# A change to a kernel

A Trainium2 kernel in raw Bass. Each change is traced through the code before it is run; then its result is given, and at the end why.

## The inputs

From the reference program:

~~~python
D_MODEL = 1024
BATCH = 1
SEQ = 512
DEPTH = 1
D_FF = 2816
ROPE_THETA = 10000.0
NORM_EPS = 1e-6
Q_BLOCK = 128
H_A = 8
Q_LORA = 384
KV_LORA = 256
D_NOPE = 64
D_ROPE_A = 32
D_V_A = 64
H_IDX = 8
D_IDX = 32
TOPK_MAX = 256
DIL_PAIRS = ((128, 1), (512, 4), (2048, 16))
N_GROUPS_B = 3
H_B = 4
D_HEAD_B = 64
N_MOD = 9
COLS = (Q_LORA, KV_LORA, D_ROPE_A, D_IDX, H_IDX, 3 * N_GROUPS_B * H_B * D_HEAD_B, 2 * D_MODEL)
D_IN = sum(COLS)
WIDTH_A = H_A * D_V_A
WIDTH_B = H_B * D_HEAD_B
CHUNK = 64
HG_HEADS = 8
HG_DK = 128
HG_DV = D_MODEL // HG_HEADS
HG_KW = HG_HEADS * HG_DK
HG_VW = HG_HEADS * HG_DV
FOX_HEADS = 8
FOX_DH = 128
FOX_W = FOX_HEADS * FOX_DH
MEM_LEN = 256
MEM_HEADS = 4
MEM_DH = D_MODEL // MEM_HEADS
N_BRANCH = 2
EPS = 1e-6
IN_SPLITS = [HG_KW, HG_KW, HG_VW, HG_VW, FOX_W, FOX_W, FOX_W, FOX_HEADS, N_BRANCH * D_MODEL]
IN_COLS = sum(IN_SPLITS)
IN_OFFSETS = list(np.cumsum(IN_SPLITS)[:-1])
_drawn_inputs = setup_inputs
def setup_inputs(seed=0):
    out = dict(first_inputs(seed))
    for name, value in second_inputs(seed + 1).items():
        if name != "x":
            out[name + "_2"] = value
    return out
def setup_inputs(seed=0):
    import zlib
    import numpy as np
    out = dict(_drawn_inputs(seed))
    spreads = {}
    factors = {'g_pre_ffn1': 2.804,
     'g_post_ffn1': 3.782,
     'g_pre_ffn2': 4.129,
     'g_post_ffn2': 5.679,
     'b_gate_2': 8.0,
     'ffn2_pre_g_2': 3.133,
     'ffn2_post_g_2': 4.302}
    for name, (base, spread) in spreads.items():
        noise = np.random.default_rng([zlib.crc32(name.encode()), seed]).standard_normal(out[name].shape)
        drawn = base * np.exp(spread * noise) if base else spread * noise
        out[name] = __import__('jax').numpy.asarray(drawn.astype(out[name].dtype))
    for name, factor in factors.items():
        out[name] = (out[name] * factor).astype(out[name].dtype)
    return out
~~~

## The kernel

This version passes the check below. Parts that the changes do not touch are left out, as marked.

~~~python
import math
from dataclasses import dataclass
import concourse.bass as bass
import numpy as np
from concourse import mybir
F32 = mybir.dt.float32
F32R = mybir.dt.float32r
I32 = mybir.dt.int32
U32 = mybir.dt.uint32
ALU = mybir.AluOpType
ACT = mybir.ActivationFunctionType
AX = mybir.AxisListType
P = 128
S = 512
D = 1024
FF = 2816
DB = D // P
FB = FF // P
TT = S // P
CH = 2048
# ... lines 21 to 28 left out
BY_DVE = 6
# ... lines 30 to 32 left out
H_A, H_IDX, H_B, HG, FOX, MEM_H, MEM = 8, 8, 4, 8, 8, 4, 256
class Signal:
    def __init__(self, nc, name, known):
        self.sem, self.n, self.at, self.known = nc.alloc_semaphore("s_" + name), 0, {}, known
    def of(self, stage):
        return Stage(self, stage)
    def up(self, *key, by=1):
        assert key not in self.at, key
        self.n += by
        self.at[key] = self.n
        return self.sem, by
# ... lines 44 to 48 left out
    def up(self, *key, by=1):
        return self.whole.up(self.stage, *key, by=by)
# ... lines 51 to 94 left out
    at, n = {}, 0
    for name, a in c.items():
        at[name] = n
        n += a.shape[1]
    return np.concatenate([a.astype(f32) for a in c.values()], 1), at
CONSTS, CONST_AT = constants()
def build(nc, io, known):
    pe, act, dve, pool, sp = nc.tensor, nc.scalar, nc.vector, nc.gpsimd, nc.sync
    book = {}
    def signal(name):
        book[name] = Signal(nc, name, known.get(name))
        return book[name]
    def sb(name, shape, dt, kb):
        return nc.alloc_sbuf_tensor_at(name, shape, dt, offset=512 + int(round(kb * 1024)))
# ... lines 109 to 111 left out
    AHI = sb("AHI", [P, DB, S], F32R, 64)
    ALO = sb("ALO", [P, DB, S], F32R, 80)
    ONES = sb("ONES", [P, P], F32, 96)
    IDENT = sb("IDENT", [P, P], F32, 96.5)
# ... lines 116 to 123 left out
    R = 104
    PS = nc.alloc_psum_tensor("PS", [P, 8, S], F32)
# ... lines 126 to 134 left out
    freed, count = {}, {"fed": 0, "taken": 0}
    def feed():
        n = count["fed"]
        if n == n_chunks:
            return
        count["fed"] += 1
        act.wait_ge(loaded[n % SLOTS], 16 * (n // SLOTS + 1))
        act.activation(WHI[:, n % SLOTS], RAW[:, n % SLOTS], ACT.Copy).then_inc(*w_high.up(n))
    def take():
        n = count["taken"]
        count["taken"] += 1
        pe.wait_ge(*w_low(n))
        return n, n % SLOTS
# ... lines 148 to 159 left out
    A = [(AHI[:, k], ALO[:, k]) for k in range(DB)]
    def three(out, slot, cols, x, first, last):
        hi, lo = x
        pe.matmul(out, WHI[:, slot, cols], hi, start=first, stop=False)
        pe.matmul(out, WHI[:, slot, cols], lo, start=False, stop=False)
        return pe.matmul(out, WLO[:, slot, cols], hi, start=False, stop=last)
    def linear(out, slot, at, step, rhs, width=P):
# ... lines 167 to 221 left out
    def residual(r, order, gain, SQ, between=(None, None), then=None, fill=None):
# ... lines 223 to 270 left out
        def on_dve():
# ... lines 272 to 281 left out
            def part(d):
# ... lines 283 to 290 left out
            def add(d):
# ... lines 292 to 323 left out
    MWF, MW = sb("MWF", [P, M_FIRST, D], F32, R), sb("MW", [P, MBLK, D], F32, R + 99)
# ... lines 325 to 342 left out
    def mod_first_weigh(n):
        b0, nb = GROUPS[n]
        part = [MWF[:, b0:b0 + nb, k * P:(k + 1) * P] for k in range(BY_DVE)]
# ... lines 346 to 351 left out
    def mod_weigh(n):
        part = [MW[:, :, k * P:(k + 1) * P] for k in range(DB)]
# ... lines 354 to 430 left out
    g_mm, u_mm, sg, tz, z_sum, z_hi, z_lo = (signal(n) for n in ("g_mm", "u_mm", "sg", "tz", "z_sum", "z_hi", "z_lo"))
# ... lines 432 to 434 left out
    def ffn(k, s, r, gain, before=None, then=None):
# ... lines 436 to 584 left out
    def gated_sum(m, rhs_a, rhs_b, SG, TZ, ZH, ZL, bias, first=None, ready_a=None):
# ... lines 586 to 602 left out
        def on_act():
# ... lines 604 to 606 left out
            for i in range(DB):
                for f in range(2):
                    act.wait_ge(*g_mm(m, i, f))
                    if i:
                        act.wait_ge(*tz(m, i - 1, f))
                    act.activation(SG[:, f], PS[:, f], ACT.Sigmoid, bias=bias(f, i)).then_inc(*sg.up(m, i, f))
                    feed()
                act.wait_ge(*z_sum(m, i))
                act.activation(ZH[:, i], TZ[:, 0], ACT.Copy).then_inc(*z_hi.up(m, i))
        def on_dve():
            if first:
                first[2]()
            for i in range(DB):
                for f in range(2):
                    dve.wait_ge(*sg(m, i, f))
                    dve.wait_ge(*u_mm(m, i, 1 - f))
                    if i and f == 0:
                        dve.wait_ge(*z_lo(m, i - 1))
                    dve.tensor_tensor(TZ[:, f], PS[:, 2 + f], SG[:, f], ALU.mult).then_inc(*tz.up(m, i, f))
                dve.wait_ge(*tz(m, i, 1))
                dve.tensor_tensor(TZ[:, 0], TZ[:, 0], TZ[:, 1], ALU.add).then_inc(*z_sum.up(m, i))
                dve.wait_ge(*z_hi(m, i))
                dve.tensor_tensor(ZL[:, i], TZ[:, 0], ZH[:, i].bitcast(F32), ALU.subtract).then_inc(*z_lo.up(m, i))
# ... lines 630 to 632 left out
    def square_linear(r, rhs, ready, mid=None, pairs=range(4), m=None):
        if m is not None:
            for f in range(2):
                pe.wait_ge(*sg(m, DB - 1, f))
        for c in pairs:
            n, slot = take()
            if c == 0:
                for q, x in enumerate(rhs):
                    pe.wait_ge(*ready(q))
                    for f in range(2):
                        at = q * 2 * P + f * P
                        y = three(PS[:, f], slot, slice(at, at + P), x, q == 0, q == len(rhs) - 1)
                        if q == len(rhs) - 1:
                            y.then_inc(*y_mm.up(r, f))
                freed[n] = y_mm(r, 1)
                continue
            for f in range(2):
                linear(PS[:, 2 * c + f], slot, f * P, 2 * P, rhs).then_inc(*y_mm.up(r, 2 * c + f))
            freed[n] = y_mm(r, 2 * c + 1)
            if c == 1 and mid:
                mid()
# ... lines 654 to 657 left out
    def mixer1():
        CQH, CQL = (sb(n, [P, 3, S], F32R, R + at) for n, at in (("CQH", 0), ("CQL", 6)))
        CKH, CKL = (sb(n, [P, 2, S], F32R, R + at) for n, at in (("CKH", 12), ("CKL", 16)))
        QKB = sb("QKB", [P, 12, S], F32, R + 20)
        VB = sb("VB", [P, 4, 768], F32, R + 44)
# ... lines 663 to 666 left out
        WID = sb("WID", [P, TT, H_IDX], F32, R + 65.5625)
# ... lines 668 to 673 left out
        WORK = sb("WORK", [P, 9 * P], F32, R + 84)
# ... lines 675 to 693 left out
        vb_mm, vb_copy, iq_mm, iq_copy, rot_mm, rot_a, rot_b, rot_out = (signal(n) for n in (
# ... lines 695 to 706 left out
        def rotated(key, bank, w, rhs, n=P):
            pe.matmul(PS[0:n, bank], w, rhs, start=True, stop=True).then_inc(*rot_mm.up(key))
        def rotate(key, x, bank, cos, sin, out, rows=slice(0, P)):
# ... lines 710 to 713 left out
            dve.tensor_tensor(T1[rows, :], x[rows, :], cos[rows, :], ALU.mult).then_inc(*rot_a.up(key))
            dve.tensor_tensor(T2[rows, :], PS[rows, bank], sin[rows, :], ALU.mult).then_inc(*rot_b.up(key))
            dve.wait_ge(*rot_a(key))
            dve.wait_ge(*rot_b(key))
            dve.tensor_tensor(out, T1[rows, :], T2[rows, :], ALU.add).then_inc(*rot_out.up(key))
# ... lines 719 to 726 left out
        def copy_vb(c, r, bank):
            act.wait_ge(*vb_mm(c, r))
            act.activation(VB[:, r, c * 256:(c + 1) * 256], PS[:, bank, 0:256], ACT.Copy).then_inc(*vb_copy.up(c, r))
        def on_pe():
# ... lines 731 to 755 left out
            pe.wait_ge(*vb_copy(0, 0))
            project_vb(0, 2, slot, 5)
            pe.wait_ge(*vb_copy(0, 1))
# ... lines 759 to 773 left out
            pe.wait_ge(*vb_copy(0, 2))
            rotated("ki", 5, ROT_KI, MISC[:, :])
            pe.wait_ge(*vb_copy(0, 3))
# ... lines 777 to 784 left out
            for u, (h, i) in enumerate(INDEXED):
                n, rows = (i + 1) * P, slice(32 * (h % 4), 32 * (h % 4) + 32)
# ... lines 787 to 790 left out
            for j in range(6):
                n, slot = take()
                for f in range(2):
# ... lines 794 to 802 left out
                    linear(PS[:, 4 + b % 4], slot, f * P, 2 * P, A).then_inc(*qkb_mm.up(b))
# ... lines 804 to 815 left out
        def on_act():
            act.wait_ge(*a_lo(1, DB - 1))
            act.dma_start(POSI[:, :], io["positions"]).then_inc(*in_pos.up(by=16))
            for dst, name in ((INV, "inv"), (ROTQ, "rot_q")):
                c = CONST_AT[name]
                act.dma_start(dst[:, :], io["consts"][:, c:c + dst.shape[-1]]).then_inc(*in_pick.up(name, by=16))
            for j, name in enumerate(("rot32", "rot64", "pick_ki", "rot_ki", "pick_kr", "rot_kr")):
                c = CONST_AT[name]
                act.dma_start(PICK[:, j], io["consts"][:, c:c + P]) \
                    .then_inc(*(in_pick.up(by=16) if j == 5 else in_pick.up(name, by=16)))
# ... lines 826 to 832 left out
            act.activation(MISC[:, :], PS[:, 5], ACT.Copy).then_inc(*misc.up())
# ... lines 834 to 845 left out
            for b in range(5):
                hi, d = ((CQH, b) if b < 3 else (CKH, b - 3))
                act.wait_ge(*lora_t(b))
                act.activation(hi[:, d], XT[:, b % 2], ACT.Copy).then_inc(*lora_hi.up(b))
# ... lines 850 to 852 left out
            for f in range(2):
                act.wait_ge(*iq_mm(f))
                act.wait_ge(*lora_lo(4 - f))
                act.activation(XT[:, f], PS[:, f], ACT.Copy).then_inc(*iq_copy.up(f))
# ... lines 857 to 867 left out
            for j in range(6):
                for f in range(2):
                    b = 2 * j + f
                    act.wait_ge(*qkb_mm(b))
                    act.activation(QKB[:, b], PS[:, 4 + b % 4], ACT.Copy).then_inc(*qkb_copy.up(b))
                feed()
        def on_dve():
# ... lines 875 to 878 left out
            for j in range(2):
                dve.tensor_scalar(ANG[:, :], PS[:, 7], INV[:, j:j + 1], None, ALU.mult).then_inc(*angle.up(j))
                dve.wait_ge(*angle(j))
                for n, shift in enumerate((0.0, 0.25)):
# ... lines 883 to 890 left out
                    for c, part in enumerate(TURN):
                        dve.scalar_tensor_tensor(out=REST[:, n], in0=TURNF[:, :], scalar=-part, in1=src,
                                                 op0=ALU.mult, op1=ALU.add).then_inc(*angle.up(j, n, c))
# ... lines 894 to 913 left out
            for b in range(5):
# ... lines 915 to 918 left out
                dve.tensor_tensor(lo[:, d], XT[:, b % 2], hi[:, d].bitcast(F32), ALU.subtract).then_inc(*lora_lo.up(b))
# ... lines 920 to 925 left out
            for u, (h, i) in enumerate(INDEXED):
                n, dst, w = (i + 1) * P, WORK[:, tile_cols(i)], WID[:, i, h:h + 1]
                dve.wait_ge(*isc_relu(u))
                if h == 0:
                    dve.tensor_scalar(dst, RL[:, u % 2, 0:n], w, None, ALU.mult).then_inc(*work.up(u))
                else:
                    dve.wait_ge(*work(u - 3))
                    dve.scalar_tensor_tensor(out=dst, in0=RL[:, u % 2, 0:n], scalar=w, in1=dst,
                                             op0=ALU.mult, op1=ALU.add).then_inc(*work.up(u))
            for i in range(1, TT):
                diag = WORK[:, tile_cols(i)][:, i * P:(i + 1) * P]
                dve.wait_ge(*work(len(INDEXED) - TT + i))
                dve.tensor_tensor(diag, diag, CAUSAL[:, :], ALU.add).then_inc(*top.up(i, "diag"))
# ... lines 939 to 955 left out
            m.then_inc(*kr_set.up())
            for b in range(12):
                dve.wait_ge(*qkb_copy(b))
                rotate(("qkb", b), QKB[:, b], b % 2, COS32, SIN32, QKB[:, b])
        on_pe()
        on_act()
        on_dve()
        VP = [sb("VP", [P, TT, P], F32, R + 75), sb("VP2", [P, TT, P], F32, 102)]
        SM = sb("SM", [P, 2, 10 * P], F32, R + 77)
# ... lines 965 to 970 stand in the diff
        def scores_of(f, i):
            bank, at = ((0, 3 * P), (1, 0), (0, 0), (2, 0))[i]
            return PS[:, 3 * f + bank, at:at + (i + 1) * P]
        def bank_of(i):
            return i or 2
        def heads_on_pe():
            chunks = {}
            def project_q(p, f):
                if f == 0:
                    chunks["heads"] = take()
                n, slot = chunks["heads"]
                if p >= 2:
                    pe.wait_ge(*vb_copy(1 + (p - 2) // 2, p % 2 * 2 + f))
                elif p:
                    pe.wait_ge(*rot_b(("q", 0, f)))
                elif f == 0:
# ... lines 987 to 1011 left out
            def values_b(p):
# ... lines 1013 to 1016 left out
                for f in range(2):
                    if p < NP - 1:
                        pe.wait_ge(*rot_b(("q", p + 1, f)))
                    else:
                        pe.wait_ge(*vb_copy(c, f))
# ... lines 1022 to 1024 left out
            def weigh(p):
                pe.wait_ge(*kr_set())
                pe.wait_ge(*k_copy(p, 1))
                for f in range(2):
# ... lines 1029 to 1033 left out
                    elif f == 0:
                        pe.wait_ge(*oa_lo(p - 1))
# ... lines 1036 to 1076 left out
        def heads_on_act():
            act.preload_act_table_set("exp_and_others")
            def copy_q(p):
                for f in range(2):
# ... lines 1081 to 1085 left out
                    act.activation(XT[0:D_QK, f], PS[0:D_QK, 6 + f], ACT.Copy).then_inc(*q_copy.up(p, f))
            def copy_k(p):
# ... lines 1088 to 1092 left out
                for f in range(2):
                    act.activation(KF[0:NOPE, f], PS[f * NOPE:(f + 1) * NOPE, 6], ACT.Copy).then_inc(*k_copy.up(p, f))
# ... lines 1095 to 1106 left out
            def copy_turned(p, f):
# ... lines 1108 to 1111 left out
                for i in ORDER:
                    act.wait_ge(*turn_mm(p, f, bank_of(i)))
                    act.activation(PT[:, 0:i + 1, i * P:(i + 1) * P],
                                   scores_of(f, i).rearrange("p (j q) -> p j q", q=P), ACT.Copy) \
# ... lines 1116 to 1119 left out
            feed()
            for p in range(NP):
                more = p < NP - 1
# ... lines 1123 to 1127 left out
                if more:
                    copy_k(p + 1)
                copy_turned(p, 1)
                if more:
                    copy_v(p + 1)
                act.wait_ge(*oa_mm(p, 1))
                act.activation(OAH[:, p], PS[:, 0], ACT.Copy).then_inc(*oa_hi.up(p))
                if more:
                    feed()
                for f in range(2):
# ... lines 1138 to 1143 stand in the diff
                    dve.wait_ge(*q_copy(p, f))
                    if p:
                        dve.wait_ge(*at_mm(p - 1, f, ORDER[-1]))
                    rotate(("q", p, f), XT[:, f], 6 + f, COSQ, SINQ, QF[0:D_QK, f], rows=slice(0, D_QK))
            def weigh(p, f):
                st = STAT[:, 32 * f:32 * f + 32]
                if p:
                    dve.wait_ge(*turn_mm(p - 1, f, ORDER[-1]))
                for i in ORDER:
                    n, c = (i + 1) * P, AT[i]
                    dve.wait_ge(*at_mm(p, f, bank_of(i)))
                    dve.memset(st[:, 12 + i:13 + i], 0.0)
                    dve.tensor_tensor_reduce(SM[:, f, c:c + n], scores_of(f, i), SEL[:, c:c + n],
                                             -D_QK ** -0.5, 3e38, ALU.add, ALU.min, st[:, i:i + 1]) \
# ... lines 1158 to 1164 left out
            for i in range(1, TT):
                dve.wait_ge(*sel(i))
            turn_q(0)
            for p in range(NP):
                weigh(p, 0)
                weigh(p, 1)
                dve.wait_ge(*oa_hi(p))
                dve.tensor_tensor(OAL[:, p], PS[:, 0], OAH[:, p].bitcast(F32), ALU.subtract).then_inc(*oa_lo.up(p))
                if p < NP - 1:
                    turn_q(p + 1)
# ... lines 1175 to 1216 stand in the diff
                pe.wait_ge(*ptb_copy(n, 1))
                if hp == 1 and r == 0 and f == 0:
                    pe.wait_ge(*ob_lo(0))
# ... lines 1220 to 1240 stand in the diff
                    st = STAT[:, 32 * u:32 * u + 32]
                    act.wait_ge(*b_low(n, 1))
                    act.activation(SMB[:, u], SMB[:, u], ACT.Exp, bias=st[:, 1:2], scale=-1.0, accum_out=st[:, 2:3]) \
                        .then_inc(*b_exp.up(n))
                if 0 < n <= NU:
                    m, u = n - 1, (n - 1) % 2
# ... lines 1247 to 1260 stand in the diff
                if n < NU:
                    (hp, r, f), u = UNITS[n], n % 2
                    st = STAT[:, 32 * u:32 * u + 32]
# ... lines 1264 to 1274 stand in the diff
                    dve.reciprocal(st[:, 3:4], st[:, 2:3]).then_inc(*b_inv.up(n))
                    dve.wait_ge(*b_inv(n))
                    dve.tensor_scalar(SMB[:, u], SMB[:, u], st[:, 3:4], None, ALU.mult).then_inc(*b_p.up(n))
                if n - 2 in (7, 15):
# ... lines 1279 to 1299 stand in the diff
            return sb(name, shape, dt, R + kb)
        OBH, OBL, OAR = at("OBH2", [P, DB, S], 0, F32R), at("OBL2", [P, DB, S], 16, F32R), at("OAR", [P, HG, S], 32)
        FQ, FK, FV = at("FQ", [P, S], 48), at("FK", [P, S], 50), at("FV", [P, TT, P], 52)
        MASKC, NEGC, PICKH = at("MASKC", [P, 10 * P], 54), at("NEGC", [P, S], 59), at("PICKH", [P, P], 61)
        LEVELS, RESET = at("LEVELS", [P, 8, P], 61.5), at("RESET", [P, S], 65.5)
        XC = [at("XC0", [P, 2, S], 67.5), at("XC1", [P, 2, S], 71.5)]
        SIG = [at("SIG0", [P, 2, S], 75.5), at("SIG1", [P, 2, S], 79.5)]
        XG, FVF, SIGG = at("XG", [P, S], 83.5), at("FVF", [P, S], 83.5), at("SIGG", [P, S], 85.5)
        B, E = at("B", [P, S], 87.5), at("E", [P, 2, S], 89.5)
# ... lines 1309 to 1313 left out
        in_bias, in_levels = signal("in_bias"), signal("in_levels")
        qf_mm, fb_mm, fdec, fdec_act, bound, bound_exp, masks_set = (signal(n) for n in (
            "qf_mm", "fb_mm", "fdec", "fdec_act", "bound", "bound_exp", "masks_set"))
        xc, ig_mm, sig_step, sig, qh, fg, kk, lf, b_scan, ks_sub, ks_exp, ks, dec_exp, qs_exp, qs = (
            signal(n) for n in ("xc", "ig_mm", "sig_step", "sig", "qh", "fg", "kk", "lf", "b_scan", "ks_sub", "ks_exp",
                                "ks", "dec_exp", "qs_exp", "qs"))
        e_sub, e_exp, e_mul, pair_mm, kept = (signal(n) for n in ("e_sub", "e_exp", "e_mul", "pair_mm", "kept"))
        ks_turn, kst, i_copy, xg, i_turn, itm, st_mm, state, gs, o_mm, o_sq, oar, ssqo = (signal(n) for n in (
            "ks_turn", "kst", "i_copy", "xg", "i_turn", "itm", "st_mm", "state", "gs", "o_mm", "o_sq", "oar", "ssqo"))
        fvf_copy, fv_turn, pick = (signal(n) for n in ("fvf_copy", "fv_turn", "pick"))
        fqk_mm, fqk_copy, fv_mm, fv_copy = (x.of("fox") for x in (q_mm, q_copy, v_mm, v_copy))
        hg_sum, hg_ln, hg_rin, to_gain, oa_hi, oa_lo = (x.of("hgrn") for x in (y_sum, y_ln, rin_y, scaled, a_hi, a_lo))
# ... lines 1326 to 1338 left out
        def on_pe():
# ... lines 1340 to 1397 left out
            for f in range(2):
                linear(PS[:, 5 + f], slot, f * P, 2 * P, A).then_inc(*fqk_mm.up(0, f))
            freed[n] = fqk_mm(0, 1)
            n, slot = take()
            linear(PS[:, 3], slot, D, P, A).then_inc(*fb_mm.up())
            linear(PS[:, 7], slot, 0, P, A).then_inc(*fv_mm.up(0))
            freed[n] = fv_mm(0)
            turn_values(0)
            for h in range(HG):
# ... lines 1407 to 1410 left out
                linear(PS[:, 0], slot, 0, 2 * P, A).then_inc(*ig_mm.up(h, 0))
                level(h, 1)
                scores(h)
                if h:
                    pe.wait_ge(*state(h - 1, TT - 2))
# ... lines 1416 to 1421 left out
                linear(PS[:, 1], slot, P, 2 * P, A).then_inc(*ig_mm.up(h, 1))
# ... lines 1423 to 1430 left out
                if more:
                    n, slot = take()
                    linear(PS[:, 0], slot, 0, 2 * P, A).then_inc(*qf_mm.up(h + 1, 0))
# ... lines 1434 to 1439 left out
                if more:
                    pe.wait_ge(*xg(h))
                    linear(PS[:, 1], slot, P, 2 * P, A).then_inc(*qf_mm.up(h + 1, 1))
# ... lines 1443 to 1445 left out
                if more:
                    n, slot = take()
                    pe.wait_ge(*f_pt(h, 2))
                    linear(PS[:, 6], slot, 0, P, A).then_inc(*fv_mm.up(h + 1))
# ... lines 1450 to 1452 left out
                if more:
                    n, slot = take()
                    pe.wait_ge(*xc(h + 1))
                    linear(PS[:, 0], slot, 0, 2 * P, A).then_inc(*fqk_mm.up(h + 1, 0))
# ... lines 1457 to 1470 left out
                pe.wait_ge(*state(h, TT - 2))
# ... lines 1472 to 1478 left out
        def on_act():
            act.wait_ge(*a_lo(4, DB - 1))
            act.dma_start(FBIAS[0:FOX, :], io["fox_bias"]).then_inc(*in_bias.up(by=16))
            for dst, name, ev in ((RESET[:, :], "reset", in_levels.up("reset", by=16)),
                                  (LEVELS[:, :, :].rearrange("p a b -> p (a b)"), "levels", in_levels.up(by=16))):
                c = CONST_AT[name]
                act.dma_start(dst, io["consts"][:, c:c + dst.shape[-1]]).then_inc(*ev)
# ... lines 1486 to 1492 left out
            def gates_of(h):
                act.wait_ge(*xc(h))
                if h >= 2:
                    act.wait_ge(*pair_mm(h - 2, 7))
                sigmoid(("qf", h), SIG[h % 2][:, :, :], XC[h % 2][:, :, :])
# ... lines 1498 to 1500 left out
            def copy_qk(h, f):
# ... lines 1502 to 1504 left out
                act.activation((FQ, FK)[f][:, :], PS[:, f if h else 5 + f], ACT.Copy).then_inc(*fqk_copy.up(h, f))
            def copy_v(h):
# ... lines 1507 to 1510 left out
                act.activation(FVF[:, :], PS[:, 6 if h else 7], ACT.Copy).then_inc(*fvf_copy.up(h))
# ... lines 1512 to 1535 left out
            for h in range(HG):
# ... lines 1537 to 1551 left out
                act.activation(IFM[:, :], PS[:, 0], ACT.Copy).then_inc(*i_copy.up(h))
# ... lines 1553 to 1563 left out
                act.activation(ITM[:, :, :], PS[:, 4].rearrange("p (c t) -> p c t", t=P), ACT.Copy).then_inc(*itm.up(h))
# ... lines 1565 to 1582 left out
                act.activation(OBH[:, h], PS[:, 5], ACT.Copy).then_inc(*fo_hi.up(h))
# ... lines 1584 to 1590 left out
        def on_dve():
# ... lines 1592 to 1597 left out
            def keys(h):
# ... lines 1599 to 1601 left out
                dve.tensor_scalar(x[:, 1], s[:, 1], OML[:, h:h + 1], LB[:, h:h + 1], ALU.mult, ALU.add).then_inc(*fg.up(h))
                dve.wait_ge(*fg(h))
                dve.tensor_scalar(s[:, 1], x[:, 1], -1.0, 1.0, ALU.mult, ALU.add).then_inc(*kk.up(h))
            b4 = B[:, :].rearrange("p (c s) -> p c s", s=P)
            def scan(h):
# ... lines 1607 to 1615 left out
                dve.tensor_tensor(KS[:, :].rearrange("p (c s) -> p c s", s=P),
                                  b4[:, :, P - 1:P].to_broadcast([P, TT, P]), b4, ALU.subtract).then_inc(*ks_sub.up(h))
# ... lines 1618 to 1620 left out
            def level_sub(h, o):
# ... lines 1622 to 1629 left out
                dve.tensor_tensor(e1, b1, anchor, ALU.subtract).then_inc(*e_sub.up(h, o))
# ... lines 1631 to 1654 left out
            def weigh_out(h):
# ... lines 1656 to 1660 left out
                dve.tensor_tensor(SSQ[:, :], SSQ[:, :], SQO[:, :], ALU.add).then_inc(*ssqo.up(h))
# ... lines 1662 to 1682 left out
            dve.tensor_tensor(x_f, low_f, t_f, ALU.subtract).then_inc(*fdec.up("log"))
# ... lines 1684 to 1686 left out
            dve.tensor_tensor_scan(low_f, t_f, x_f, 0.0, ALU.mult, ALU.add).then_inc(*fdec.up("sum"))
            dve.wait_ge(*fdec("sum"))
            dve.tensor_scalar(NEGC[0:FOX, :], low_f, -math.sqrt(P), None, ALU.mult).then_inc(*fdec.up("neg"))
            dve.wait_ge(*bound_exp())
            dve.tensor_scalar(LB[:, :], LB[:, :], 1.0, None, ALU.add).then_inc(*bound.up("one"))
# ... lines 1692 to 1694 left out
            dve.tensor_scalar(OML[:, :], LB[:, :], -1.0, 1.0, ALU.mult, ALU.add).then_inc(*bound.up("oml"))
# ... lines 1696 to 1702 left out
            for h in range(HG):
# ... lines 1704 to 1711 left out
                for i in ORDER:
# ... lines 1713 to 1716 left out
                    dve.tensor_tensor_reduce(SMF[:, c:c + n], scores_of(i, n), MASKC[:, c:c + n], -P ** -0.5, 3e38,
                                             ALU.add, ALU.min, STATF[:, i:i + 1]).then_inc(*f_low.up(h, i))
# ... lines 1719 to 1734 left out
                dve.tensor_copy(STATE[:, 0], PS[:, 3, 0:P]).then_inc(*state.up(h, 0))
                for c in range(1, TT - 1):
                    dve.wait_ge(*state(h, c - 1))
                    dve.scalar_tensor_tensor(out=STATE[:, c], in0=STATE[:, c - 1], scalar=DEC[:, c:c + 1],
                                             in1=PS[:, 3, c * P:(c + 1) * P], op0=ALU.mult, op1=ALU.add) \
                        .then_inc(*state.up(h, c))
# ... lines 1741 to 1751 left out
                dve.tensor_tensor(OBL[:, h], PS[:, 5], OBH[:, h].bitcast(F32), ALU.subtract).then_inc(*fo_lo.up(h))
# ... lines 1753 to 1761 left out
        OAH, OAL = at("OAH2", [P, DB, S], 64, F32R), at("OAL2", [P, DB, S], 80, F32R)
# ... lines 1763 to 1766 left out
        def norm_on_act():
# ... lines 1768 to 1771 left out
            for h in range(HG):
                act.wait_ge(*to_gain(h))
                act.activation(OAH[:, h], TO[:, h % 2], ACT.Copy).then_inc(*oa_hi.up(h))
        def norm_on_dve():
            dve.wait_ge(*hg_rin())
            for h in range(HG + 1):
                if h < HG:
                    if h >= 2:
                        dve.wait_ge(*oa_lo(h - 2))
                    dve.scalar_tensor_tensor(out=TO[:, h % 2], in0=OAR[:, h], scalar=vec("hg_norm_g_2", h, 1),
                                             in1=RIN[:, :], op0=ALU.mult, op1=ALU.mult).then_inc(*to_gain.up(h))
                if h:
                    dve.wait_ge(*oa_hi(h - 1))
                    dve.tensor_tensor(OAL[:, h - 1], TO[:, (h - 1) % 2], OAH[:, h - 1].bitcast(F32), ALU.subtract) \
                        .then_inc(*oa_lo.up(h - 1))
        ZH, ZL = at("ZH2", [P, DB, S], 32, F32R), at("ZL2", [P, DB, S], 48, F32R)
        SG, TZ = at("SG2", [P, 2, S], 96), at("TZ2", [P, 2, S], 100)
# ... lines 1789 to 1794 left out
    def memory(z, then):
# ... lines 1796 to 1816 left out
        def norm_on_act():
# ... lines 1818 to 1826 left out
            for d in range(DB):
                act.wait_ge(*mem_t(d))
                act.activation(MH[:, d], TM[:, d % 2], ACT.Copy).then_inc(*mem_hi.up(d))
        def norm_on_dve():
            dve.wait_ge(*mem_rin())
            for d in range(DB):
# ... lines 1833 to 1835 left out
                dve.tensor_tensor(ML[:, d], TM[:, d % 2], MH[:, d].bitcast(F32), ALU.subtract).then_inc(*mem_lo.up(d))
        act.wait_ge(*z_lo(1, DB - 1))
        act.dma_start(MEMT[:, :, :], io["memT"].rearrange("(k p) n -> p k n", p=P)).then_inc(*in_mem.up(by=16))
# ... lines 1839 to 1912 left out
        def on_act():
            def k(h):
                if h:
                    act.wait_ge(*m_s(h - 1))
                for f in range(2):
                    act.wait_ge(*m_mm("k", h, f))
                    act.activation(MK[:, f], PS[:, 2 + f, 0:MEM], ACT.Copy).then_inc(*m_copy.up("k", h, f))
# ... lines 1920 to 1923 left out
            for h in range(MEM_H):
# ... lines 1925 to 1933 left out
                for j in range(2):
                    act.wait_ge(*m_mm("v", h, j))
                    act.activation(MV[:, j], PS[:, 6 + j, 0:MEM], ACT.Copy).then_inc(*m_copy.up("v", h, j))
# ... lines 1937 to 1939 left out
                for j in range(2):
                    act.wait_ge(*m_turn(h, j))
                    act.activation(PTM[:, j], PS[:, 4 + j], ACT.Copy).then_inc(*m_pt.up(h, j))
                for f in range(2):
                    act.wait_ge(*mo_mm(h, f))
                    act.activation(OMH[:, 2 * h + f], PS[:, 6 + f], ACT.Copy).then_inc(*mo_hi.up(h, f))
# ... lines 1946 to 1991 left out
    ffn(2, 3, 3, coef(6), before=norms[3])
    prenorm(4, lambda d: x_new(3, d), vec("mix_pre_g_2"))
    memory(mixer2(), norms[6])
    ffn(3, 6, 6, coef(7), before=norms[6])
# ... lines 1996 to 1998 left out
    for d in range(DB):
        act.wait_ge(*x_new(6, d))
        act.dma_start(io["out"][d * P:(d + 1) * P, :], X[:, d]).then_inc(s_out, 16)
# ... lines 2002 to 2004 left out
def weight_chunks(w):
    out = []
    def blocks(a, rows=P):
        return a.reshape(-1, P, a.shape[1]).transpose(1, 0, 2).reshape(P, -1)
    def chunk(*parts):
        a = np.concatenate(parts, 1)
        out.append(np.pad(a, ((0, 0), (0, CH - a.shape[1]))))
    def ffn(gate, up, down):
        for i in range(FB // 2):
            chunk(blocks(gate[:, i * 256:(i + 1) * 256]))
            chunk(blocks(up[:, i * 256:(i + 1) * 256]))
        for c in range(FB // 2):
            chunk(blocks(down[c * 256:(c + 1) * 256]))
    def square(a, pairs=None):
        for i in pairs or range(a.shape[1] // 256):
            chunk(blocks(a[:, i * 256:(i + 1) * 256]))
    w1 = {k: v[0] for k, v in w.items()}
    ffn(w1["w_gate1"], w1["w_up1"], w1["w_down1"])
    w_in = np.concatenate([w1["w_in"][:, :712], np.zeros((D, 56), np.float32)], 1)
    for i in range(3):
        chunk(blocks(w_in[:, i * 256:(i + 1) * 256]))
    square(w1["w_in"][:, 2248:2504])
    chunk(blocks(w1["w_iq"].reshape(Q_LORA, -1)))
    square(w1["w_in"][:, 712:2248])
    def heads(i):
        hs = slice(2 * i, 2 * i + 2)
        chunk(blocks(w1["w_uq"][:, hs].reshape(Q_LORA, -1)), blocks(w1["w_uk"][:, hs].reshape(KV_LORA, -1)),
              blocks(w1["w_uv"][:, hs].reshape(KV_LORA, -1)))
    heads(0)
    heads(1)
    square(w1["w_in"][:, 2504:2760])
    heads(2)
    heads(3)
# ... lines 2038 to 2045 stand in the diff
    ffn(w2["ffn1_w_in"][:, :FF], w2["ffn1_w_in"][:, FF:], w2["ffn1_w_down"])
    q_a, f_a, i_a, g_a, q_b, k_b, v_b = (w2["w_in"][:, n * D:(n + 1) * D] for n in range(7))
    f_b, gates = w2["w_in"][:, 7 * D:7 * D + FOX], w2["w_in"][:, 7 * D + FOX:]
    def pair(a, b, h):
        c = slice(h * P, (h + 1) * P)
        chunk(blocks(np.concatenate([a[:, c], b[:, c]], 1)))
    pair(q_a, f_a, 0)
    pair(q_b, k_b, 0)
    chunk(blocks(v_b[:, 0:P]), blocks(np.pad(f_b, ((0, 0), (0, P - FOX)))))
    for h in range(HG):
        pair(i_a, g_a, h)
        if h < HG - 1:
            pair(q_a, f_a, h + 1)
            chunk(blocks(v_b[:, (h + 1) * P:(h + 2) * P]))
            pair(q_b, k_b, h + 1)
    for d in range(DB):
        c = slice(d * P, (d + 1) * P)
        chunk(blocks(gates[:, :D][:, c]), blocks(w2["w_branch_b"][:, c]))
        chunk(blocks(gates[:, D:][:, c]), blocks(w2["w_branch_a"][:, c]))
    square(w2["w_out"])
    for h in range(MEM_H):
        c = slice(h * MEM, (h + 1) * MEM)
        for a in ((w2["w_mkv"][:, :D], w2["w_mq"]) if h == 0 else (w2["w_mq"], w2["w_mkv"][:, :D])) + (w2["w_mkv"][:, D:],):
            chunk(blocks(a[:, c]))
# ... lines 2070 to 2074 left out
def kernel(**inputs):
# ... lines 2076 to 2090 left out
    for _ in range(2):
        nc = _bacc.Bacc("TRN2", target_bir_lowering=False, num_devices=1, dynamic_dma_scratch_size=256)
        io = {n: nc.dram_tensor(f"in_{n}", a.shape, mybir.dt.from_np(a.dtype), kind="ExternalInput").ap()
              for n, a in arrays.items()}
        io["out"] = nc.dram_tensor("out_xT", (D, S), F32, kind="ExternalOutput").ap()
# ... lines 2096 to 2098 left out
~~~

## The check

Each version is built for the chip and then run in the instruction-level simulator with its race detector on. The run must end, and the outputs must be finite and agree with the reference within bounds. A version can fail by a data race, a semaphore race, a deadlock, NaN or inf, wrong values, a read of memory that it has not written, or a refusal by the build. The simulator fills memory that was never written with NaN and refuses most reads of bytes that still belong to an earlier tile.

## Change 1, to the kernel above

~~~diff
--- before.py
+++ after.py
@@ -965,6 +965,8 @@
         PT = sb("PT", [P, TT, S], F32, R + 87)
         OAH, OAL = sb("OAH", [P, 4, S], F32R, R + 103), sb("OAL", [P, 4, S], F32R, R + 111)
         NP = H_A // 2
+        MASKB = sb("MASKB", [P, 9, P], F32, R + 15.5)
+        in_maskb = signal("in_maskb")
         oa_mm, oa_hi, oa_lo = out_mm, out_hi, out_lo
         AT = [0, P, 3 * P, 6 * P]
         ORDER = (0, 2, 1, 3)
@@ -1138,6 +1140,10 @@
                     copy_vb(1 + p // 2, p % 2 * 2 + f, 6 + f)
                 if p % 2:
                     feed()
+                if p == NP - 1:
+                    c = CONST_AT["near0"]
+                    act.dma_start(MASKB[:, :, :], io["consts"][:, c:c + 9 * P].rearrange("p (m k) -> p m k", k=P)) \
+                        .then_inc(*in_maskb.up(by=16))
         def heads_on_dve():
             def turn_q(p):
                 for f in range(2):
@@ -1175,42 +1181,62 @@
         heads_on_pe()
         heads_on_act()
         heads_on_dve()
-        MASKB = sb("MASKB", [P, 9, P], F32, R + 67)
-        SMB = sb("SMB", [P, 2, 6 * P], F32, R + 77)
-        PTB = sb("PTB", [P, 2, 6 * P], F32, R + 87)
+        SMB = sb("SMB", [P, 2, 6 * P], F32, R + 8)
+        PTB = sb("PTB", [P, 2, 6 * P], F32, R + 67)
         OBH, OBL = sb("OBH", [P, 2, S], F32R, R + 0), sb("OBL", [P, 2, S], F32R, R + 4)
-        in_maskb = signal("in_maskb")
+        GA, GB, GC = (sb(n, [P, k, S], F32, R + at) for n, k, at in (("GA", 4, 95), ("GB", 4, 56), ("GC", 8, 73)))
         b_mm, b_low, b_exp, b_inv, b_p, bt_mm, ptb_copy, ob_mm, ob_hi, ob_lo = (x.of("dilated") for x in (
             at_mm, at_low, at_exp, at_inv, at_p, turn_mm, pt_copy, out_mm, out_hi, out_lo))
+        g_copy = signal("g_copy")
         UNITS = [(hp, r, f) for hp in range(2) for r in range(4) for f in range(2)]
         NU = len(UNITS)
+        PARTS = [3] * 14 + [2, 2, 1, 1]
+        def gates_of(i):
+            buf, k = ((GA, i), (GB, i - 2), (GC, i - 4), (GC, i - 4))[i // 2]
+            return buf[:, 2 * k:2 * k + 2]
         def units_on_pe():
+            state = {"part": 0}
+            def gate_part():
+                g, part = divmod(state["part"], 3)
+                state["part"] += 1
+                if g % 2 == 0 and part == 0:
+                    state["n"], state["slot"] = take()
+                n, slot = state["n"], state["slot"]
+                if g >= 2 and part == 0:
+                    pe.wait_ge(*g_copy(g - 2))
+                elif part == 0:
+                    pe.wait_ge(*vb_copy(2, 3))
+                for q in range(*((0, 3), (3, 6), (6, 8))[part]):
+                    at = q * 2 * P + g % 2 * P
+                    m = three(PS[:, 5 + g % 2], slot, slice(at, at + P), A[q], q == 0, q == DB - 1)
+                if part == 2:
+                    m.then_inc(*g_mm.up(0, g // 2, g % 2))
+                    if g % 2:
+                        freed[n] = g_mm(0, g // 2, 1)
             def scores(n):
                 (hp, r, f), u = UNITS[n], n % 2
                 rows = slice(f * 64, f * 64 + 64)
-                if n >= 2:
-                    pe.wait_ge(*b_low(n - 2, 1))
-                elif n == 0:
+                if n:
+                    pe.wait_ge(*b_low(n - 1, 1))
+                else:
                     pe.wait_ge(*oa_lo(NP - 1))
                 for j in range(4):
-                    m = pe.matmul(PS[:, 2 * u, j * P:(j + 1) * P], QKB[rows, hp, r::4], QKB[rows, 6 + hp, j::4],
+                    m = pe.matmul(PS[:, 0, j * P:(j + 1) * P], QKB[rows, hp, r::4], QKB[rows, 6 + hp, j::4],
                                   start=True, stop=True)
                 for grp in (1, 2):
-                    m = pe.matmul(PS[:, 2 * u + 1, (grp - 1) * P:grp * P], QKB[rows, 2 * grp + hp, r::4],
+                    m = pe.matmul(PS[:, 1, (grp - 1) * P:grp * P], QKB[rows, 2 * grp + hp, r::4],
                                   QKB[rows, 6 + 2 * grp + hp, r::4], start=True, stop=True)
                 m.then_inc(*b_mm.up(n))
             def turned(n):
                 u = n % 2
                 pe.wait_ge(*b_p(n))
-                if n >= 2:
-                    pe.wait_ge(*ptb_copy(n - 2, 0))
+                if n:
+                    pe.wait_ge(*ptb_copy(n - 1, 1))
                 for j in range(4):
-                    m = pe.transpose(PS[:, 4 + u, j * P:(j + 1) * P], SMB[:, u, j * P:(j + 1) * P], IDENT[:, :])
+                    m = pe.transpose(PS[:, 2, j * P:(j + 1) * P], SMB[:, u, j * P:(j + 1) * P], IDENT[:, :])
                 m.then_inc(*bt_mm.up(n, 0))
-                if n >= 1:
-                    pe.wait_ge(*ptb_copy(n - 1, 1))
                 for j in range(2):
-                    m = pe.transpose(PS[:, 6, j * P:(j + 1) * P], SMB[:, u, S + j * P:S + (j + 1) * P], IDENT[:, :])
+                    m = pe.transpose(PS[:, 3, j * P:(j + 1) * P], SMB[:, u, S + j * P:S + (j + 1) * P], IDENT[:, :])
                 m.then_inc(*bt_mm.up(n, 1))
             def values(n):
                 (hp, r, f), u = UNITS[n], n % 2
@@ -1220,21 +1246,26 @@
                 for j in range(6):
                     grp, res = (0, j) if j < 4 else (j - 3, r)
                     c = grp * 256 + (2 * hp + f) * 64
-                    m = pe.matmul(PS[f * 64:f * 64 + 64, 7, r * P:(r + 1) * P], VB[:, res, c:c + 64],
+                    m = pe.matmul(PS[f * 64:f * 64 + 64, 4, r * P:(r + 1) * P], VB[:, res, c:c + 64],
                                   PTB[:, u, j * P:(j + 1) * P], start=j == 0, stop=j == 5)
                 m.then_inc(*ob_mm.up(n))
             for n in range(NU + 2):
+                gate_part()
                 if n < NU:
                     scores(n)
+                if PARTS[n] > 1:
+                    gate_part()
                 if 0 < n <= NU:
                     turned(n - 1)
+                if PARTS[n] > 2:
+                    gate_part()
                 if n > 1:
                     values(n - 2)
         def units_on_act():
-            act.wait_ge(*oa_lo(NP - 1))
-            c = CONST_AT["near0"]
-            act.dma_start(MASKB[:, :, :], io["consts"][:, c:c + 9 * P].rearrange("p (m k) -> p m k", k=P)) \
-                .then_inc(*in_maskb.up(by=16))
+            def keep_gate(g):
+                act.wait_ge(*g_mm(0, g // 2, g % 2))
+                act.activation(gates_of(g // 2)[:, g % 2], PS[:, 5 + g % 2], ACT.Copy).then_inc(*g_copy.up(g))
+            done = 0
             for n in range(NU + 2):
                 if n < NU:
                     u = n % 2
@@ -1247,14 +1278,19 @@
                     act.wait_ge(*bt_mm(m, 0))
                     if m >= 2:
                         act.wait_ge(*ob_mm(m - 2))
-                    act.activation(PTB[:, u, 0:S], PS[:, 4 + u], ACT.Copy).then_inc(*ptb_copy.up(m, 0))
+                    act.activation(PTB[:, u, 0:S], PS[:, 2], ACT.Copy).then_inc(*ptb_copy.up(m, 0))
                     act.wait_ge(*bt_mm(m, 1))
-                    act.activation(PTB[:, u, S:S + 2 * P], PS[:, 6, 0:2 * P], ACT.Copy).then_inc(*ptb_copy.up(m, 1))
+                    act.activation(PTB[:, u, S:S + 2 * P], PS[:, 3, 0:2 * P], ACT.Copy).then_inc(*ptb_copy.up(m, 1))
+                if sum(PARTS[:n + 1]) >= 3 * (done + 1):
+                    keep_gate(done)
+                    done += 1
                 if n - 2 in (7, 15):
                     hp = UNITS[n - 2][0]
                     act.wait_ge(*ob_mm(n - 2))
                     act.activation(OBH[:, hp].rearrange("p (a r) -> p a r", r=4),
-                                   PS[:, 7].rearrange("p (r a) -> p a r", r=4), ACT.Copy).then_inc(*ob_hi.up(hp))
+                                   PS[:, 4].rearrange("p (r a) -> p a r", r=4), ACT.Copy).then_inc(*ob_hi.up(hp))
+                if n % 2 and n < NU:
+                    feed()
         def units_on_dve():
             dve.wait_ge(*in_maskb())
             for n in range(NU + 2):
@@ -1264,11 +1300,11 @@
                     dve.wait_ge(*b_mm(n))
                     if n >= 2:
                         dve.wait_ge(*bt_mm(n - 2, 1))
-                    dve.tensor_tensor_reduce(SMB[:, u, 0:S], PS[:, 2 * u],
+                    dve.tensor_tensor_reduce(SMB[:, u, 0:S], PS[:, 0],
                                              MASKB[:, 3 - r:7 - r].rearrange("p m k -> p (m k)"), -0.125, 3e38,
                                              ALU.add, ALU.min, st[:, 0:1]).then_inc(*b_low.up(n, 0))
                     dve.wait_ge(*b_low(n, 0))
-                    dve.tensor_tensor_reduce(SMB[:, u, S:S + 2 * P], PS[:, 2 * u + 1, 0:2 * P],
+                    dve.tensor_tensor_reduce(SMB[:, u, S:S + 2 * P], PS[:, 1, 0:2 * P],
                                              MASKB[:, 7:9].rearrange("p m k -> p (m k)"), -0.125, st[:, 0:1],
                                              ALU.add, ALU.min, st[:, 1:2]).then_inc(*b_low.up(n, 1))
                     dve.wait_ge(*b_exp(n))
@@ -1279,21 +1315,67 @@
                     hp = UNITS[n - 2][0]
                     dve.wait_ge(*ob_hi(hp))
                     dst = OBL[:, hp].rearrange("p (a r) -> p a r", r=4)
-                    dve.tensor_tensor(dst, PS[:, 7].rearrange("p (r a) -> p a r", r=4),
+                    dve.tensor_tensor(dst, PS[:, 4].rearrange("p (r a) -> p a r", r=4),
                                       OBH[:, hp].rearrange("p (a r) -> p a r", r=4).bitcast(F32), ALU.subtract) \
                         .then_inc(*ob_lo.up(hp))
         units_on_pe()
         units_on_act()
         units_on_dve()
         ZH, ZL = sb("ZH", [P, DB, S], F32R, R + 20), sb("ZL", [P, DB, S], F32R, R + 36)
-        SG, TZ = sb("SG", [P, 2, S], F32, R + 77), sb("TZ", [P, 2, S], F32, R + 81)
+        TZ = sb("TZ", [P, 2, S], F32, R + 52)
         SQ = sb("SQ_mix1", [P, 2, S], F32, R + 88)
-        pe.wait_ge(*ob_lo(1))
-        gated_sum(0, [(OAH[:, k], OAL[:, k]) for k in range(4)], [(OBH[:, k], OBL[:, k]) for k in range(2)],
-                  SG, TZ, ZH, ZL, lambda f, i: 0.0)
+        BRANCHES = ([(OAH[:, k], OAL[:, k]) for k in range(4)], [(OBH[:, k], OBL[:, k]) for k in range(2)])
+        def sum_on_pe():
+            at = 0
+            for i in range(DB):
+                if i >= 2:
+                    pe.wait_ge(*tz(0, i - 2, 1))
+                for f, rhs in enumerate(BRANCHES):
+                    if i == 0 and f:
+                        pe.wait_ge(*ob_lo(1))
+                    for q, x in enumerate(rhs):
+                        if at % 16 == 0:
+                            n, slot = take()
+                        m = three(PS[:, 2 * (i % 2) + f], slot, slice(at % 16 * P, (at % 16 + 1) * P), x,
+                                  q == 0, q == len(rhs) - 1)
+                        at += 1
+                        if at % 16 == 0:
+                            freed[n] = u_mm(0, i, f)
+                    m.then_inc(*u_mm.up(0, i, f))
+        def sum_on_act():
+            act.preload_act_table_set("sigmoid_and_others")
+            def open_gates(i):
+                g = gates_of(i)
+                act.activation(g, g, ACT.Sigmoid).then_inc(*sg.up(0, i))
+            act.wait_ge(*g_copy(2 * DB - 1))
+            open_gates(0)
+            for i in range(DB):
+                if i + 1 < DB:
+                    open_gates(i + 1)
+                act.wait_ge(*z_sum(0, i))
+                act.activation(ZH[:, i], TZ[:, 0], ACT.Copy).then_inc(*z_hi.up(0, i))
+                if i in (1, 3, 6):
+                    feed()
+        def sum_on_dve():
+            for i in range(DB):
+                dve.wait_ge(*sg(0, i))
+                for f in range(2):
+                    dve.wait_ge(*u_mm(0, i, f))
+                    if i and f == 0:
+                        dve.wait_ge(*z_lo(0, i - 1))
+                    dve.tensor_tensor(TZ[:, f], PS[:, 2 * (i % 2) + f], gates_of(i)[:, f], ALU.mult) \
+                        .then_inc(*tz.up(0, i, f))
+                dve.wait_ge(*tz(0, i, 1))
+                dve.tensor_tensor(TZ[:, 0], TZ[:, 0], TZ[:, 1], ALU.add).then_inc(*z_sum.up(0, i))
+                dve.wait_ge(*z_hi(0, i))
+                dve.tensor_tensor(ZL[:, i], TZ[:, 0], ZH[:, i].bitcast(F32), ALU.subtract).then_inc(*z_lo.up(0, i))
+        sum_on_pe()
+        sum_on_act()
+        sum_on_dve()
         act.wait_ge(*z_lo(0, DB - 1))
         act.preload_act_table_set("natural_log_exp_and_others")
-        square_linear(1, [(ZH[:, k], ZL[:, k]) for k in range(DB)], lambda q: z_lo(0, q), m=0)
+        pe.wait_ge(*tz(0, DB - 2, 1))
+        square_linear(1, [(ZH[:, k], ZL[:, k]) for k in range(DB)], lambda q: z_lo(0, q))
         residual(1, list(range(DB)), coef(3), SQ)
     def mixer2():
         def at(name, shape, kb, dt=F32):
@@ -2038,8 +2120,11 @@
     square(w1["w_in"][:, 2760:3016])
     for d in range(DB):
         c = slice(d * P, (d + 1) * P)
-        chunk(blocks(w1["w_in"][:, 3016:4040][:, c]), blocks(w1["w_up_b"][:, c]))
-        chunk(blocks(w1["w_in"][:, 4040:5064][:, c]), blocks(w1["w_up_a"][:, c]))
+        chunk(blocks(np.concatenate([w1["w_in"][:, 3016:4040][:, c], w1["w_in"][:, 4040:5064][:, c]], 1)))
+    ups = [blocks(w1[n][:, d * P:(d + 1) * P]) for d in range(DB) for n in ("w_up_a", "w_up_b")]
+    ups = np.concatenate(ups, 1)
+    for c in range(0, ups.shape[1], CH):
+        chunk(ups[:, c:c + CH])
     square(w1["w_o"])
     ffn(w1["w_gate2"], w1["w_up2"], w1["w_down2"])
     w2 = {k[:-2]: v[0] for k, v in w.items() if k.endswith("_2") and v.ndim == 3}
~~~

### Trace

1. The hunks in order:
- Heads setup: MASKB moves from R+67 to R+15.5 (4608 B, to R+20); `in_maskb` is created earlier.
- End of `heads_on_act`: the MASKB load is issued at p=3.
- Units: SMB R+8..14, PTB R+67..73, GA R+95..103, GB R+56..64, GC R+73..89; signal `g_copy`. Scores use banks 0 and 1, turns 2 and 3, values 4, gates 5 and 6.
- `units_on_act`: gate copies and eight feeds. `units_on_dve`: new banks.
- Sum: TZ R+52..56, in-place sigmoid, banks 0..3, three feeds, key `sg(0, i)`.
- `square_linear`: `m=0` is replaced by a wait on `tz(0, 6, 1)`.
- `weight_chunks`: eight gate chunks, then packed up chunks.

2. MASKB lies over the end of CKH (R+12..16) and all of CKL (R+16..20). Can its DMA overtake the K/V projections? In `heads_on_act`, `copy_k(3)` and `copy_v(3)` run at p=2; at p=3 ACT also waits for `oa_mm(p, 1)` before reaching the DMA. The last value output cannot exist before the last projections. DVE opens with `dve.wait_ge(*in_maskb())`, and the increment is 16. Two names over the same bytes, both declared early, also occur at XG/FVF (83.5). This closes.

3. SMB, 2·768·4 = 6144 B, ends at R+14, below MASKB; OBL ends at R+8. Its first write follows `b_mm(0)`, behind PE's wait for `oa_lo(3)`, so CQL and CKH have no reader left. PTB ends exactly where GC starts. GC covers dead VP, SM and part of PT. TZ covers the end of VB: the first TZ write needs `u_mm(0,0,0)`, issued after `values(15)`, and matmuls complete in order. ZH/ZL over QKB and VB follow the same event. SQ (R+88..92) meets GC's last KiB, but gate 7 is read by `tz(0,7,*)`, before `z_lo(0,7)` and so before the complete `y_mm`. The residents of R+56..64 and R+67..75, and the address of STAT, are in omitted lines; nothing printed places a live buffer under GB or PTB.

4. Part counts: 14·3+2+2+1+1 = 48 = 16 gates·3, over 18 trips. Trip 0 runs q=0..2, 3..5, 6..7 of gate 0. Trip 7 completes gate 7. Trip 13 completes gate 13. Trip 14 runs two parts of gate 14, trip 15 finishes it and starts gate 15, trips 16 and 17 finish 15. ACT's test gives one copy per trip through n=13, none at 14 (44<45), gate 14 at 15 (46≥45), none at 16, gate 15 at 17. Each accumulation has one start at q=0 and owns its bank, so the interleaved scores do not clear its written bits.

5. Does gate 0 overwrite bank 5 before the heads leave it? It is issued before `scores(0)`, hence before the `oa_lo(3)` wait, but `pe.wait_ge(*vb_copy(2, 3))` guards it. On ACT that copy comes after `copy_turned(3, 1)`, and ScalarE is strict FIFO. The DVE reads of those scores precede the turns. Gate 1 uses bank 6, emptied by the `(2,2)` copy before `(2,3)`. Later gates wait for `g_copy(g - 2)`.

6. Single score banks: `scores(n)` waits for `b_low(n-1,1)`, DVE's second reduction, and the first was explicitly waited before it. `turned(n)` waits for `ptb_copy(n-1,1)` before writing banks 2 and 3. Bank 4 keeps the old value pattern; reuse at unit 8 waits for `ob_lo(0)`. No different-engine access to a bank is left open.

7. Feeds: the heads take six chunks and feed 1+3+2 = 6, so the lead is unchanged. New chunks are 8+3 = 11; feeds are 8 (n=1,3,...,15) and 3 (i=1,3,6). The values of SLOTS and the lead are omitted; the tight case of two slots and a lead of two is traced. At n=1 ACT feeds gate chunk 2, needing chunk 0 free at `g_mm(0,0,1)`, already waited by `keep_gate(1)`. At n=13 it feeds up chunk 0. At n=15 it feeds up chunk 1, needing gate chunk 7 free, which is gate 15, finished by PE only in trip 17. Is that a cycle? Before this feed ACT has issued exp(15), PTB copy 14 and `g_copy(14)`. PE trip 16 needs `b_p(15)` and `ptb_copy(14,1)`, both available; trip 17 begins with `gate_part()` before `values(15)`. Gate 15 therefore completes without ACT trip 16. No cycle.

8. Sum feeds: blocks run 4+2 per d, 48 in all, three chunks of 16. Block 15 is i=2,f=0,q=3, so chunk U0 frees at `u_mm(0,2,0)`. Block 31 is i=5,f=0,q=1; U1 is freed late, at `u_mm(0,5,0)`, which also needs blocks 32 and 33 from U2. ACT feeds U2 at i=1, which needs `u_mm(0,2,0)`, which needs only `tz(0,0,1)`. ACT feeds W0 at i=3, needing `u_mm(0,5,0)`; PE needs `tz(0,3,1)`, already behind `z_sum(0,3)`, and U2. At i=6 the feed of W1 needs `u_mm(0,7,1)`, whose guard `tz(0,5,1)` is done. No cycle here either. Asking for `u_mm` before its `.up` is a forward lookup like the other PE waits.

9. Packed order: a has 512/128 = 4 blocks and b has 256/128 = 2, matching BRANCHES. The gate columns put 3016:4040 at f=0. The old DVE waited for `u_mm(m, i, 1 - f)`: f=0 waited for the second chunk's product, `w_up_a`. Thus gate 0 multiplies branch a, as in the new pairing. `gates_of` gives GA for i=0,1, GB for 2,3 and GC slices 0..7 for 4..7. Values agree.

10. `act.wait_ge(*g_copy(2 * DB - 1))` covers all copies before any in-place sigmoid; DVE waits for `sg(0,i)`. Banks alternate 0/1 and 2/3; PE waits for `tz(0,i-2,1)`. At i=0 banks 0/1 are free through `b_p(15)`, at i=1 banks 2/3 through the PTB wait in `values(15)`. TZ reuse waits for `z_lo(0,i-1)`. Each product has one PSUM input. The projection starts on banks 0/1 after `tz(0,6,1)`; banks 2/3 come after all `z_lo`, including i=7. Table sets are sigmoid and then the log/exp set, with Copy in every set.

11. `sg.up(0, i)` is now a two-part key. If the omitted FFN used that same form for k=0, `assert key not in self.at, key` would stop the build. The FFN keys are omitted, so no collision is established. `g_copy` adds one semaphore; the total is not printed.

12. No fault follows from the printed lines. The riskiest new access is gate 0's write to bank 5 before `scores(0)`, closed by `pe.wait_ge(*vb_copy(2, 3))`; the riskiest schedule is the feed at n=15, closed by the leading `gate_part()` of trip 17. What remains is the omitted key form and omitted addresses. The forecast is a pass.

Verdict before the run: it passes the check (chance of passing: 77 in 100).

### Result

The version passed the check. It also gave the right result on a Trainium2 chip.

## Why change 1 passed

A near version failed with a data race:

~~~text
PsumBankConflict: PSUM bank conflict (core 0): PE WRITE(PS) and the earlier Activation READ(PS) both use PSUM bank 6, partitions 0-31, and nothing orders them: the earlier instruction is Activation instruction #319 and engine PE is only synchronized with Activation instructions through #318.
Prior Instruction I-6350 : ACT Activation wait:S[s_vb_mm]>=11 out=[dt.float32@VB_4079_set+2048:[[3072, 128], [1, 256]]] in=[dt.float32@PS_set+3072:[[4096, 128], [1, 256]], 0, 1, 0] func=ActivationFunctionType.Copy  update:S[s_vb_copy]++1
[cut]
~~~

From that version to this one:

~~~diff
--- before.py
+++ after.py
@@ -1205,4 +1205,6 @@
                 if g >= 2 and part == 0:
                     pe.wait_ge(*g_copy(g - 2))
+                elif part == 0:
+                    pe.wait_ge(*vb_copy(2, 3))
                 for q in range(*((0, 3), (3, 6), (6, 8))[part]):
                     at = q * 2 * P + g % 2 * P
~~~

The place most easily broken is the gates' first use of PSUM banks 5 and 6. The heads still use bank 6 late: ACT runs `copy_vb(1 + p // 2, p % 2 * 2 + f, 6 + f)`, and at p=3, f=0 this is the copy of (2, 2) out of bank 6. Gate 1 writes `PS[:, 5 + g % 2]`, bank 6, and opens trip 1, ahead of `scores(1)` and `turned(0)`. By then PE has waited for `oa_lo(NP - 1)`, which reaches ACT only through `oa_hi(3)`, issued before the two value copies.

The near version lacks `pe.wait_ge(*vb_copy(2, 3))`. Its message fits exactly: wait `s_vb_mm` >= 11 is key (2, 2), the tenth-to-twelfth keys being (2, 1) to (2, 3); input offset 3072 is 6·512, bank 6; output offset 2048 is 2·768 + 2·256. PE was synchronized only through #318, the read was #319.

With the wait, gates 0 and 1 follow copy (2, 3). ScalarE is strict FIFO, so copy (2, 2) is done too. Later gates wait for `g_copy(g - 2)`. The deciding rule, from the message and the Trainium skill's PSUM page, is that two engines' accesses to one bank and quadrant must be ordered, reads included.

The trace in hindsight. The forecast was right. Step 5 decided it, with the wait on `vb_copy(2, 3)` and "Gate 1 uses bank 6, emptied by the `(2,2)` copy". Step 12 puts gate 0's bank 5 first, while the near run reported bank 6; the closing line is the same. Recounted: 48 parts over 18 trips, 8 + 3 feeds for 11 chunks, 48 up blocks in three chunks. Step 7 rested on an assumed slot count and lead, step 8 on an unprinted lookup, step 3 on unprinted residents, step 11 on the FFN's `sg` keys. The pass settles in the simulator that the key does not collide, the build has semaphores enough and nothing deadlocks; the chip run gave the right result as well.

To carry over. When new matmuls are slipped in ahead of an existing phase's first wait, check for each bank and quadrant they write the last access by each other engine, reads and writes, and that the writing engine is ordered after it, for example by a wait, direct or through another engine, on that access or a later compute instruction of its strict FIFO queue; a wait that reaches only an earlier event of the same engine does not cover it.
